# A change to a kernel

A Trainium2 kernel in raw Bass. Each change is traced through the code before it is run; then its result is given, and at the end why.

## The inputs

From the reference program:

~~~python
D_MODEL = 2048
BATCH = 1
SEQ = 256
DEPTH = 1
D_POOL = D_MODEL // 2
POOL_WINDOWS = (2, 4, 8, 16)
POOL_GROUPS = len(POOL_WINDOWS)
POOL_GW = D_POOL // POOL_GROUPS
D_HGRN = D_MODEL // 2
HGRN_HEAD_DIM = 128
HGRN_HEADS = D_HGRN // HGRN_HEAD_DIM
CHUNK = 64
D_IN = D_POOL + 4 * D_HGRN + 2 * D_MODEL
D_FF = ((8 * D_MODEL // 3 + 127) // 128) * 128
CONV_WIDTH = 3
PLE_DIM = 256
EPS = 1e-6
kernel_name = "hybrid_pool_hgrn2_gated_block"
_drawn_inputs = setup_inputs
def setup_inputs(seed: int = 0) -> dict:
    key = jax.random.key(seed)
    ks = jax.random.split(key, 24)
    f32 = jnp.float32
    def nrm(k, shape, scale):
        return jax.random.normal(k, shape, f32) * scale
    L = DEPTH
    return {
        "x": nrm(ks[0], (BATCH, SEQ, D_MODEL), 1.0),
        "p": nrm(ks[1], (DEPTH, BATCH, SEQ, PLE_DIM), 1.0),
        "ln_mix_w": 1.0 + nrm(ks[2], (L, D_MODEL), 0.02),
        "w_in": nrm(ks[3], (L, D_MODEL, D_IN), D_MODEL ** -0.5),
        "pool_mix_w": nrm(ks[4], (L, POOL_GROUPS, POOL_GW, POOL_GW), POOL_GW ** -0.5),
        "pool_scale": 1.0 + nrm(ks[5], (L, D_POOL), 0.02),
        "hgrn_lb_logits": nrm(ks[6], (DEPTH + 1, D_HGRN), 0.1),
        "hgrn_norm_w": 1.0 + nrm(ks[7], (L, D_HGRN), 0.02),
        "w_branch_a": nrm(ks[8], (L, D_POOL, D_MODEL), D_POOL ** -0.5),
        "w_branch_b": nrm(ks[9], (L, D_HGRN, D_MODEL), D_HGRN ** -0.5),
        "w_out": nrm(ks[10], (L, D_MODEL, D_MODEL), D_MODEL ** -0.5),
        "ln_ffn_w": 1.0 + nrm(ks[11], (L, D_MODEL), 0.02),
        "w_up": nrm(ks[12], (L, D_MODEL, 2 * D_FF), D_MODEL ** -0.5),
        "conv_w": nrm(ks[13], (L, CONV_WIDTH, 2 * D_FF), CONV_WIDTH ** -0.5),
        "conv_b": nrm(ks[14], (L, 2 * D_FF), 0.01),
        "w_down": nrm(ks[15], (L, D_FF, D_MODEL), D_FF ** -0.5),
        "ln_ple_w": 1.0 + nrm(ks[16], (L, D_MODEL), 0.02),
        "w_ple_gate": nrm(ks[17], (L, D_MODEL, D_MODEL), D_MODEL ** -0.5),
        "w_ple": nrm(ks[18], (L, PLE_DIM, D_MODEL), PLE_DIM ** -0.5),
        "ln_final_w": 1.0 + nrm(ks[19], (D_MODEL,), 0.02),
    }
def setup_inputs(seed=0):
    import zlib
    import numpy as np
    out = dict(_drawn_inputs(seed))
    spreads = {}
    factors = {'ln_mix_w': 3.473,
     'pool_scale': 59.1,
     'hgrn_norm_w': 78.232,
     'ln_ffn_w': 14.316,
     'conv_b': 27.988,
     'ln_ple_w': 200.0,
     'ln_final_w': 24.504,
     'w_ple_gate': 22.832,
     'p': 8.0,
     'w_ple': 8.0}
    for name, (base, spread) in spreads.items():
        noise = np.random.default_rng([zlib.crc32(name.encode()), seed]).standard_normal(out[name].shape)
        drawn = base * np.exp(spread * noise) if base else spread * noise
        out[name] = __import__('jax').numpy.asarray(drawn.astype(out[name].dtype))
    for name, factor in factors.items():
        out[name] = (out[name] * factor).astype(out[name].dtype)
    return out
~~~

## The kernel

This version passes the check below. Parts that the changes do not touch are left out, as marked.

~~~python
from contextlib import ExitStack
import concourse.bass as bass
import numpy as np
from concourse import mybir
ALU = mybir.AluOpType
ACT = mybir.ActivationFunctionType
AX_X = mybir.AxisListType.X
F32 = mybir.dt.float32
F32R = mybir.dt.float32r
I32 = mybir.dt.int32
P = 128
SEQ = 256
# ... lines 13 to 23 left out
KF = D_FF // P
PLE = 256
EPS = 1e-6
NCOL = 512
# ... lines 28 to 36 left out
RING = 4
LEAD = RING - 1
UK = KD // 2
UB = D_POOL // P // 2
UD = (KF + 1) // 2
NUP = (D_FF + FW - 1) // FW
MIX = 10 * UK
WOUT = MIX + NQ * 2 * (UK + UB)
UP = WOUT + NQ * UK
DOWN = UP + NUP * UK
GATE = DOWN + NQ * UD
UNITS = GATE + NQ * (UK + 1)
# ... lines 49 to 69 left out
def out_unit(p, i, a=0):
    return WOUT + 2 * UK * p + OUT_ORDER.index((i, a))
# ... lines 72 to 75 left out
    return UP + UK * (j + 1)
def down_slot(n):
# ... lines 78 to 84 stand in the diff
N_OUTS = sum(map(len, OUT_AT))
SEVENS = ([gate_unit(n, i) for n in range(1, NQ) for i in GATES_AT] + [out_unit(p, i) for p in range(2) for i in OUT_AT[p]]
          + [down_unit(p, i) for p in range(2) for i in SEVEN_AT[p]])
SEVEN = {u: q for q, u in enumerate(SEVENS)}
OUT_FORMS = [2, 4, 3]
DOWN_FORMS = len(GATES_AT) + len(OUT_FORMS)
FORM = ([f for n in range(1, NQ) for f in range(len(GATES_AT))] + [len(GATES_AT) + OUT_FORMS.index(i) for p in range(2) for i in OUT_AT[p]]
# ... lines 92 to 94 left out
SUMS_AT.update((WOUT + at, len(GATES_AT) + f) for f, at in enumerate([-12, -9, 12]))
SUMS_AT.update((max(u - 4, DOWN + UK), FORM[q]) for u, q in SEVEN.items() if u >= DOWN)
FIRST_FORM_AT = min(s for s in SUMS_AT if s >= DOWN)
# ... lines 98 to 103 stand in the diff
    return gate_slot(n) + 1
def chunk_end(c):
# ... lines 106 to 134 left out
AUX = {name: a for a, (_, name) in enumerate(AUX_USES)}
# ... lines 136 to 152 left out
SPLIT_TB = 3
# ... lines 154 to 156 left out
def plus(base, per, it):
    return base if it is None else it * per + base
def build(nc, x, x_t, p_t, vecs, convs, w_in, pool_mix_w, w_branch_a, w_branch_b, w_out, w_up, w_down,
          w_ple_gate, w_ple, ln_final_w, ident_c, levels_c, counts_c, out):
    with ExitStack() as ctx:
        def sem(name):
            return ctx.enter_context(nc.semaphore(name))
        def sb(name, shape, dt=F32, where=ctx):
            return where.enter_context(nc.sbuf_tensor(name, shape, dt))
# ... lines 166 to 190 left out
        raw = sb("raw", [P, RING, 2, NCOL])
        w_hi = sb("w_hi", [P, RING, 2, NCOL], F32R)
        w_lo = sb("w_lo", [P, RING, 2, NCOL], F32R)
# ... lines 194 to 234 left out
        ffn = ExitStack()
        aT_hi = sb("aT_hi", [P, KF, SEQ], F32R, ffn)
        aT_lo = sb("aT_lo", [P, KF, SEQ], F32R, ffn)
# ... lines 238 to 243 left out
        up_tmp.close()
        w_sums = sb("w_sums", [P, 4, NCOL], F32, ffn)
# ... lines 246 to 251 stand in the diff
        last = ExitStack()
        lnf = sb("lnf", [P, D], F32, last)
# ... lines 254 to 257 left out
        last.close()
        main = ctx.enter_context(nc.psum_tensor("main", [P, 2, TB, NCOL], F32))
        aux = ctx.enter_context(nc.psum_tensor("aux", [P, 2, 2 * NCOL], F32))
# ... lines 261 to 266 stand in the diff
        raw_half = [sem(f"raw_half{r}") for r in range(RING)]
        junk_set, first_hi, hi_half, lo_half = map(sem, ("junk_set", "first_hi", "hi_half", "lo_half"))
        sq_part, sum_part = sem("sq_part"), sem("sum_part")
        const_in, vec_in, conv_in, tok_in, late_in, p_in, lnf_in, out_done = map(
            sem, ("const_in", "vec_in", "conv_in", "tok_in", "late_in", "p_in", "lnf_in", "out_done"))
        lb_ready, scan_keep_set, half_set = map(sem, ("lb_ready", "scan_keep_set", "half_set"))
        xT_hi_ready, xT_ready = map(sem, ("xT_hi_ready", "xT_ready"))
        tok_ready = sem("tok_ready")
        qT_ready, sig_f, gate_lin, gate_f, log_f, b_ready = map(
            sem, ("qT_ready", "sig_f", "gate_lin", "gate_f", "log_f", "b_ready"))
        arg_ready, dec_ready, qk_ready = map(sem, ("arg_ready", "dec_ready", "qk_ready"))
        arg_part = sem("arg_part")
        sc_zero, sc_ready, scX_ready = map(sem, ("sc_zero", "sc_ready", "scX_ready"))
        v_ready, g_sig, g_ready = map(sem, ("v_ready", "g_sig", "g_ready"))
        o_ready, o_sq, o_sum, o_ms, o_root, o_rstd, o_gated, o_normed = map(
            sem, ("o_ready", "o_sq", "o_sum", "o_ms", "o_root", "o_rstd", "o_gated", "o_normed"))
        obT_hi_ready, obT_ready = map(sem, ("obT_hi_ready", "obT_ready"))
        pad_set, uT_ready, sums_ready, means_ready, dT_ready, yaT_hi_ready, yaT_ready = map(
            sem, ("pad_set", "uT_ready", "sums_ready", "means_ready", "dT_ready", "yaT_hi_ready", "yaT_ready"))
        mixw_hi_ready, dT_hi_ready, mixw_lo_ready, dT_lo_ready = map(
            sem, ("mixw_hi_ready", "dT_hi_ready", "mixw_lo_ready", "dT_lo_ready"))
        gates_ready, gated, m_ready, mT_hi_ready, mT_ready = map(
            sem, ("gates_ready", "gated", "m_ready", "mT_hi_ready", "mT_ready"))
        x_new, sq_ready, ms_sum, ms_ready, root_ready, rstd_ready = map(
            sem, ("x_new", "sq_ready", "ms_sum", "ms_ready", "root_ready", "rstd_ready"))
        z_half, z_read, z_ready, conv0, conv1, conv2, sig_u, prod_u, act_ready, aT_hi_ready, aT_ready = map(
            sem, ("z_half", "z_read", "z_ready", "conv0", "conv1", "conv2", "sig_u", "prod_u", "act_ready", "aT_hi_ready", "aT_ready"))
        pT_hi_ready, pT_ready, sig_ready, emb_ready, y_pre = map(
            sem, ("pT_hi_ready", "pT_ready", "sig_ready", "emb_ready", "y_pre"))
        w_diffs, w_summed, w_sums_hi_ready, w_sums_ready, w_sums_done = map(
            sem, ("w_diffs", "w_summed", "w_sums_hi_ready", "w_sums_ready", "w_sums_done"))
        a_joined, a_sum_part, a_summed, a_sums_hi_ready, a_sums_ready = map(
            sem, ("a_joined", "a_sum_part", "a_summed", "a_sums_hi_ready", "a_sums_ready"))
        x2_turned, copied, combined = map(sem, ("x2_turned", "copied", "combined"))
        m_turned, gate_sums = sem("m_turned"), sem("gate_sums")
        gate_done, ple_done, end_sq, base_sum, base_ready, end_ms, end_root, end_rstd = map(
            sem, ("gate_done", "ple_done", "end_sq", "base_sum", "base_ready", "end_ms", "end_root", "end_rstd"))
        y_low, y_high = sem("y_low"), sem("y_high")
        newton = sem("newton")
# ... lines 306 to 308 left out
        w_up_v, w_down_v, w_pg_v, w_ple_v = map(row_tiles, (w_up, w_down, w_ple_gate, w_ple))
        def aux_flat(name):
            return aux[:, AUX[name] % 2, :]
        def aux_blocks(name, n=4):
# ... lines 313 to 318 stand in the diff
            if C_MIX <= c < C_WOUT and (c - C_MIX) % 4 >= 2:
                return aux[:, 1 - (c - C_MIX) % 2, tb * NCOL:tb * NCOL + width]
# ... lines 321 to 349 left out
        def width_of(u, it):
            return 2 * LAST_FW if it is None and UP <= u < UP + UK else NCOL
# ... lines 352 to 370 left out
        block = ctx.enter_context(nc.Block())
        @block.sync
# ... lines 373 to 379 stand in the diff
                slot_split(u)
                n = min(2, w.shape[1] - k)
                sp.dma_start(raw[:, u % RING, 0:n, :], w[:, k:k + n, col:col + NCOL]).then_inc(raw_full[u % RING], 32)
            def up_unit(u, k, col, width, it=None):
                def src(c):
                    at = slice(c, c + width) if it is None else bass.ds(it * (2 * FW) + c, width)
                    return w_up_v[:, k:k + 2, at]
                slot_split(u, it)
                sp.dma_start(raw[:, u % RING, :, 0:width], src(col)).then_inc(raw_full[u % RING], 16)
                sp.dma_start(raw[:, u % RING, :, width:2 * width], src(D_FF + col)).then_inc(raw_full[u % RING], 16)
            x_v = x[0].rearrange("(b p) n -> p b n", p=P)
            def x_piece(i):
                at = slice(KD + 2 * i * SEQ if i else 0, KD + 2 * (i + 1) * SEQ)
                sp.dma_start(x_all[:, at], x_t[:, at]).then_inc(x_in[i], 16)
            def x_tok_piece(u):
                if u in X_TOK_AT:
                    n = X_TOK_AT.index(u)
                    sp.wait_ge(w_sums_done, 2 * N_GATES)
                    sp.dma_start(x_tok[:, :, cols(n)], x_v[:, :, cols(n)]).then_inc(tok_in, 16)
            def half_rows(u):
                slot_split(u)
                at = slice(PROJ[0], PROJ[0] + NCOL)
                if u:
                    sp.dma_start(raw[:, u % RING, 0, :], w_in_v[:, 2 * u, at]).then_inc(raw_half[u % RING], 16)
                sp.dma_start(raw[:, u % RING, 1, :], w_in_v[:, 2 * u + 1, at]).then_inc(raw_full[u % RING], 32)
# ... lines 405 to 409 left out
            for u in range(UK, MIX):
                rows(u, w_in_v, 2 * (u % UK), PROJ[u // UK])
                if u == 14:
                    sp.dma_start(convT[:], convs).then_inc(conv_in, 16)
                    sp.dma_start(levels[:], levels_c).then_inc(late_in, 16)
                    sp.dma_start(counts[:], counts_c).then_inc(late_in, 16)
                    sp.dma_start(mixw[:].rearrange("p g a n -> p (g a) n"),
# ... lines 417 to 438 left out
            with sp.Fori(0, UP_PAIRS) as it:
# ... lines 440 to 442 left out
            u = DOWN
            for p in range(2):
                for i in range(UD):
                    for a in range(2):
                        rows(u, w_down_v, 2 * i, (2 * p + a) * NCOL)
                        u += 1
            for n in range(NQ):
                for i in range(UK):
                    rows(u, w_pg_v, 2 * i, n * NCOL)
                    u += 1
                    if n == 0 and i == 5:
                        sp.wait_ge(units_done, GATE)
                        sp.dma_start(p_raw[:], p_t).then_inc(p_in, 16)
                        sp.dma_start(lnf[:], ln_final_w.rearrange("(a n) -> a n", a=1).to_broadcast([P, D])).then_inc(lnf_in, 16)
# ... lines 457 to 459 left out
            def send(tb, at):
                sp.dma_start(out_v[:, tb, at], x_tok[:, tb, at]).then_inc(out_done, 16)
            sp.wait_ge(y_high, 2)
            send(0, slice(2 * NCOL, D))
            sp.wait_ge(y_low, 1)
            send(0, slice(0, 2 * NCOL))
            sp.wait_ge(y_high, 3)
            send(1, cols(2))
            sp.wait_ge(y_low, 2)
            send(1, cols(0))
            sp.wait_ge(y_high, 4)
            send(1, cols(3))
            sp.wait_ge(y_low, 3)
            send(1, cols(1))
            sp.wait_ge(out_done, 16 * 6)
        @block.tensor
        def _(pe):
# ... lines 477 to 522 left out
            def row_tile(u, c, i, n, hi, lo, k, a, tb, width=NCOL, tiles=2):
# ... lines 524 to 526 left out
                wh = w_hi[:, u % RING, a, 0:width]
                wl = w_lo[:, u % RING, a, 0:width]
                first, end = i == 0 and a == 0, i == n - 1 and a == tiles - 1
                pe.matmul(acc, th, wh, start=first, stop=False)
# ... lines 531 to 537 stand in the diff
                mm.then_inc(units_done, 1)
            def first_row_tile():
                wh, wl = w_hi[:, 0, 0, :], w_lo[:, 0, 0, :]
# ... lines 541 to 551 left out
            def first_unit():
                first_row_tile()
                pe.wait_ge(xT_ready, 2)
                pe.wait_ge(lo_full, 1)
                for tb in range(TB):
                    mm = row_tile(0, 0, 0, UK, xT_hi, xT_lo, 0, 1, tb)
                mm.then_inc(units_done, 1)
# ... lines 559 to 579 left out
                return aT_hi[:, k, tb * P:(tb + 1) * P], aT_lo[:, k, tb * P:(tb + 1) * P]
            def act_sum(q, k):
# ... lines 582 to 593 stand in the diff
                        mm = triple(down_acc(2 * p + a, tb), *act_block(2 * i + t, tb), *ring_tile(u, t),
                                    start=i == 0 and t == 0, stop=2 * i + t == KF - 1)
                mm.then_inc(units_done, 1)
# ... lines 597 to 603 stand in the diff
                            pe.wait_ge(xT_ready, 4 * (2 * NQ + 2))
                        else:
# ... lines 606 to 611 left out
                mm.then_inc(units_done, 1)
            def down_sums(u, p, i, half):
                q = SEVEN[u]
                first, end = i == SEVEN_AT[p][0], i == SEVEN_AT[p][-1]
# ... lines 616 to 621 left out
                    mm = triple(down_acc(2 * p, 1), *act_block(2 * i + 1, 1), *sum_tile(q, 3), start=False, stop=False)
                mm.then_inc(w_sums_done, 1)
# ... lines 624 to 630 stand in the diff
                                    start=i == 0 and t == 0, stop=i == UK - 1 and t == 1)
                mm.then_inc(units_done, 1)
# ... lines 633 to 639 stand in the diff
                    triple(gate_product(0), *x_block_t(2 * i, 0), *ring_tile(u, 0), start=first, stop=end)
                    mm = triple(main[:, 0, 0, :], *x_block_t(2 * i + 1, 0), *ring_tile(u, 1), start=False, stop=False)
# ... lines 642 to 644 left out
                mm.then_inc(units_done, 1)
# ... lines 646 to 658 left out
            def m_block_t(k, tb):
                return mT_hi[:, k, tb * P:(tb + 1) * P], mT_lo[:, k, tb * P:(tb + 1) * P]
# ... lines 661 to 667 stand in the diff
                            pe.wait_ge(xT_ready, 4 * (NQ + 2))
                        else:
# ... lines 670 to 675 left out
                mm.then_inc(units_done, 1)
# ... lines 677 to 689 left out
            def turn_x2(n):
                pe.wait_ge(x_new, 2 * (NQ + n + 1))
                for b in range(4):
                    for tb in range(TB):
# ... lines 694 to 700 stand in the diff
                    pe.wait_ge(x_new, 2 * (NQ - 1))
                def long_rows():
                    for a in range(2):
                        k = 2 * i + a
                        for b in range(blocks):
                            mm = pe.matmul(up_acc(j, b), w_hi[:, u % RING, a, b * P:(b + 1) * P],
                                           xT[:, k, :, :].rearrange("p h t -> p (h t)"), start=(k == 0), stop=(k == KD - 1))
                    return mm
                def short_rows():
                    for a in range(2):
                        k = 2 * i + a
                        for b in range(blocks):
                            mm = pe.matmul(up_acc(j, b)[:, 0:SEQ], w_lo[:, u % RING, a, b * P:(b + 1) * P], xT[:, k, 0, :],
# ... lines 714 to 721 left out
                mm.then_inc(units_done, 1)
# ... lines 723 to 823 left out
            for c in range(C_MIX):
                for i in range(c == 0, UK):
                    if c == 0:
# ... lines 827 to 831 left out
                        pe.wait_ge(lo_full, i + 1)
                        for tb in range(TB):
                            mm = row_tile(u, c, i, UK, xT_hi, xT_lo, 2 * i, 1, tb)
                        mm.then_inc(units_done, 1)
# ... lines 836 to 838 left out
            for n in range(NQ):
# ... lines 840 to 862 left out
                for k, (hi, lo) in enumerate(((yaT_hi, yaT_lo), (obT_hi, obT_lo))):
# ... lines 864 to 898 left out
            u = DOWN
            for p in range(2):
# ... lines 901 to 904 left out
                for i in range(UD):
                    if p == 0:
                        pe.wait_ge(aT_ready, min(i + 2, NUP))
                    for a in range(2):
                        if i in SEVEN_AT[p]:
# ... lines 910 to 917 left out
            for n in range(NQ):
                c = C_GATE + 2 * n
                for i in range(UK if n < NQ - 1 else UK - SPLIT_TB):
# ... lines 921 to 927 left out
                    chunk_unit(u, c + 1, 0, 1, pT_hi, pT_lo, 0)
                    u += 1
# ... lines 930 to 943 stand in the diff
                    mm.then_inc(ple_done, 1)
                    continue
                for b in range(2):
# ... lines 947 to 949 left out
                    for a in range(2):
                        wh, wl = (w[:, (u + SPLIT_TB) % RING, a, b * FW:(b + 1) * FW] for w in (w_hi, w_lo))
# ... lines 952 to 957 left out
        def _(ac):
            def split_hi(u, it=None):
# ... lines 960 to 965 stand in the diff
                if it is None and u - 1 in SEVEN:
                    ac.activation(w_hi[:, u % RING, 1, :], raw[:, u % RING, 1, :], ACT.Copy).then_inc(hi_full, 1)
                    return
                ac.activation(w_hi[:, u % RING, :, 0:w], raw[:, u % RING, :, 0:w], ACT.Copy).then_inc(hi_full, 1)
            def store(c, dst, norm, done, func=ACT.Copy):
                chunk_done(ac, c)
                ac.wait_ge(rstd_ready, norm + 1)
                for tb in range(TB):
                    ac.activation(dst(tb), main_acc(c, tb), func, scale=rstd[:, norm, tb:tb + 1]).then_inc(done, 1)
            def x_hi(i):
                ac.wait_ge(x_in[i], 16)
                for k in (2 * i, 2 * i + 1):
                    ac.activation(xT_hi[:, k, :], x_raw[:, k, :], ACT.Copy, scale=ln_mix[:, k:k + 1]).then_inc(xT_hi_ready, 1)
            def hi_blocks(name, dst, first, vec, done):
# ... lines 980 to 985 left out
                for b in range(4):
                    ac.activation(dst[:, first + b, :], src[:, b, :], ACT.Copy,
                                  scale=vecT[:, vec + b:vec + b + 1]).then_inc(done, 1)
            def half_hi(u):
                ac.wait_ge(raw_half[u % RING], 16 * (u // RING + 1))
                if u >= RING:
                    ac.wait_ge(units_done, u - RING + 1)
                ac.activation(w_hi[:, u % RING, 0, :], raw[:, u % RING, 0, :], ACT.Copy).then_inc(hi_half, 1)
                ac.wait_ge(raw_full[u % RING], 32 * (u // RING + 1))
                ac.activation(w_hi[:, u % RING, 1, :], raw[:, u % RING, 1, :], ACT.Copy).then_inc(hi_full, 1)
# ... lines 996 to 1004 left out
            def decay(g, l):
                ac.wait_ge(arg_ready, STEPS * g + l + 1)
                e = dec[:, l % 2, :]
                if l == 0:
                    ac.activation(dec[:, 1, :], e, ACT.Exp, scale=-1.0)
# ... lines 1010 to 1023 left out
            def hgrn(g, s):
# ... lines 1025 to 1029 left out
                if s == (STORE0 + 2, END[4] + 3)[g]:
# ... lines 1031 to 1033 left out
                    ac.activation(qT[:], aux_blocks(f"qT{g}"), ACT.Copy).then_inc(qT_ready, 1)
# ... lines 1035 to 1037 left out
                if s == END[c + 1] + 2:
                    aux_arrived(ac, f"fT{g}")
                    ac.activation(kT[:], aux_blocks(f"fT{g}"), ACT.Sigmoid, scale=-1.0).then_inc(sig_f, 1)
# ... lines 1041 to 1055 left out
                if s == level_slot(g, LAST) + 4:
                    aux_arrived(ac, f"prod{g}.{LAST}")
                    src = aux_flat(f"prod{g}.{LAST}")[:, 0:NCOL].rearrange("p (h t) -> p h t", h=4)
                    ac.activation(scX[:], src, ACT.Copy).then_inc(scX_ready, 1)
                if s == PV[g] + 1:
                    aux_arrived(ac, f"pv{g}")
                    ac.activation(dec[:, 0, :], aux_flat(f"pv{g}"), ACT.Copy).then_inc(o_ready, 1)
            def pool_branch(g, s):
                if s == END[8 + g] + 4:
                    ac.wait_ge(late_in, 16 * 3)
                    ac.activation(mixw_hi[:, 2 * g:2 * g + 2], mixw[:, 2 * g:2 * g + 2], ACT.Copy).then_inc(mixw_hi_ready, 1)
                if s == END[8 + g] + 6 + g:
# ... lines 1068 to 1070 left out
                    ac.activation(dT_hi[:], dT[:], ACT.Copy).then_inc(dT_hi_ready, 1)
# ... lines 1072 to 1074 left out
                if s == END[8 + g] + 2:
# ... lines 1076 to 1078 left out
                    ac.activation(uT[:, 0, :, PAD:], aux_blocks(f"uT{g}"), ACT.Copy).then_inc(uT_ready, 1)
            def up_post(j, i, it=None):
                nf = 2 if j else 1
                f0 = lambda f: slice(f, f + 1) if it is None else bass.ds(it * 4 + f, 1)
                if i == 0:
                    chunk_done(ac, C_UP + j, it)
                    ac.activation(z[:, 0:2 * nf, :], up_acc(j, slice(0, 2 * nf))[:, :, SEQ:NCOL], ACT.Copy).then_inc(z_half, 1)
                if i == 1:
                    ac.wait_ge(z_ready, plus(j + 1, 2, it))
                    for b in range(2 * nf):
                        f = up_tile(j) + b % nf + KF * (b // nf)
                        last_op = ac.activation(cv[:, b, :], z[:, b, :], ACT.Identity,
                                                scale=convT[:, 2, f0(f)], bias=convT[:, 3, f0(f)])
                    last_op.then_inc(conv0, 1)
                if i == 4:
                    ac.wait_ge(conv2, plus(j + 1, 2, it))
                    ac.activation(act_sig[:, 0:nf, :], cv[:, 0:nf, :], ACT.Sigmoid).then_inc(sig_u, 1)
                if i == 6:
                    ac.wait_ge(act_ready, plus(j + 1, 2, it))
                    k = slice(up_tile(j), up_tile(j) + nf) if it is None else bass.ds(it * 4 + up_tile(j), nf)
                    ac.activation(aT_hi[:, k, :], act[:, 0:nf, :], ACT.Copy).then_inc(aT_hi_ready, 1)
            def sums_hi(q, part):
                if part == 0:
# ... lines 1102 to 1104 left out
                    ac.activation(form_parts(q)[0].rearrange("p k t -> p (k t)"), a_sums[:].rearrange("p k t -> p (k t)"),
                                  ACT.Copy).then_inc(a_sums_hi_ready, 1)
                else:
# ... lines 1108 to 1111 left out
                    ac.activation(sums_parts(q)[0][:, 2 * half:2 * half + 2, :], w_sums[:, 2 * half:2 * half + 2, :],
                                  ACT.Copy).then_inc(w_sums_hi_ready, 1)
            def merged_hi(n):
                ac.wait_ge(m_turned, n + 1)
                ac.activation(mT_hi[:, 4 * n:4 * n + 4, :], m_blocks(), ACT.Copy).then_inc(mT_hi_ready, 1)
            def slot(s):
# ... lines 1118 to 1132 left out
                for n in range(1, NQ):
                    if s == GATES_COMBINE_AT[n] - 1:
# ... lines 1135 to 1137 left out
                        ac.activation(w_sums[:, 0, :], gate_product(0), ACT.Copy).then_inc(copied, 1)
                    for k, sig in enumerate((sig_a, sig_b)):
                        if s == merge_slot(n, k) + 2:
                            for tb in range(TB):
                                ac.wait_ge(gate_sums, 4 * (n - 1) + 2 * k + tb + 1)
                                ac.activation(sig[:, tb, :], sig[:, tb, :], ACT.Sigmoid,
                                              scale=rstd[:, 0, tb:tb + 1]).then_inc(gates_ready, 1)
                for p in range(2):
                    if s == OUT_COMBINE_AT[p] - 1:
                        done = 2 * (N_GATES + sum(map(len, OUT_AT[:p + 1])))
                        ac.wait_ge(w_sums_done, done)
                        ac.wait_ge(w_sums_ready, done)
                        ac.activation(w_sums[:, 0, :], gate_product(0), ACT.Copy).then_inc(copied, 1)
                    if s == COMBINE_AT[p] - 1:
                        ac.wait_ge(w_sums_done, 2 * N_SEVEN[p])
                        ac.wait_ge(w_sums_ready, 2 * N_SEVEN[p])
                        ac.activation(w_sums[:, 0, :], product(p, 0), ACT.Copy).then_inc(copied, 1)
# ... lines 1155 to 1191 left out
                if UP + UK <= s < UP + 2 * UK or DOWN <= s < DOWN + UK:
                    up_post((s - UP) // UK - 1, s % UK)
                if s == P_T + 1:
                    ac.wait_ge(p_in, 16)
                    ac.activation(pT_hi[:], p_raw[:], ACT.Copy).then_inc(pT_hi_ready, 1)
            ac.dma_start(raw[:, 0, 0, :], w_in_v[:, 0, PROJ[0]:PROJ[0] + NCOL]).then_inc(raw_half[0], 16)
# ... lines 1198 to 1201 left out
            ac.activation(w_hi[:, 0, 1, :], raw[:, 0, 1, :], ACT.Copy).then_inc(hi_full, 1)
# ... lines 1203 to 1215 left out
            for s in range(DOWN, UNITS - SPLIT_TB):
                slot(s)
            def end_gate(tb):
# ... lines 1219 to 1221 left out
                ac.activation(sig_g[:, tb, :], main_acc(C_GATE + 2 * NQ - 2, tb), ACT.Sigmoid,
                              scale=rstd[:, 2, tb:tb + 1]).then_inc(sig_ready, 1)
            def end_square(tb, b, count):
# ... lines 1225 to 1228 left out
                at = slice((NQ - 1) * NCOL, D) if b is None else slice((NQ - 1) * NCOL + b * FW, (NQ - 1) * NCOL + (b + 1) * FW)
                ac.activation(junk[:, 0:at.stop - at.start], x_tok[:, tb, at], ACT.Square,
                              accum_out=ssq_end[:, tb, b or 0:(b or 0) + 1]).then_inc(end_sq, 1)
            def end_scale(tb, at):
                ac.activation(x_tok[:, tb, at], x_tok[:, tb, at], ACT.Copy, scale=rstd[:, 3, tb:tb + 1]).then_inc(y_low, 1)
# ... lines 1234 to 1242 left out
            end_scale(1, cols(0))
            end_scale(1, cols(1))
# ... lines 1245 to 1251 stand in the diff
                if it is None and u - 1 in SEVEN:
                    dve.tensor_tensor(w_lo[:, u % RING, 1, :], raw[:, u % RING, 1, :], w_hi[:, u % RING, 1, :].bitcast(F32),
                                      ALU.subtract).then_inc(lo_full, 1)
                    return
                dve.tensor_tensor(w_lo[:, u % RING, :, 0:w], raw[:, u % RING, :, 0:w], w_hi[:, u % RING, :, 0:w].bitcast(F32),
                                  ALU.subtract).then_inc(lo_full, 1)
            def half_lo(u):
                dve.wait_ge(hi_half, u)
                dve.tensor_tensor(w_lo[:, u % RING, 0, :], raw[:, u % RING, 0, :], w_hi[:, u % RING, 0, :].bitcast(F32),
                                  ALU.subtract).then_inc(lo_half, 1)
                dve.wait_ge(hi_full, u + 1)
                dve.tensor_tensor(w_lo[:, u % RING, 1, :], raw[:, u % RING, 1, :], w_hi[:, u % RING, 1, :].bitcast(F32),
                                  ALU.subtract).then_inc(lo_full, 1)
            def sum_rows(q):
# ... lines 1266 to 1268 left out
                dve.tensor_tensor(x_raw[:, 0:4, :], x_raw[:, 0:4, :], x_raw[:, 4 * q:4 * q + 4, :], ALU.add).then_inc(sum_part, 1)
                if q == 3:
                    for n in (2, 1):
                        dve.wait_ge(sum_part, 5 - n)
                        dve.tensor_tensor(x_raw[:, 0:n, :], x_raw[:, 0:n, :], x_raw[:, n:2 * n, :], ALU.add).then_inc(sum_part, 1)
# ... lines 1274 to 1290 left out
            def rsqrt(ms, first, tmp, dst, done):
                step(dve.tensor_tensor(tmp, first, first, ALU.mult))
                step(dve.scalar_tensor_tensor(out=tmp, in0=tmp, scalar=-0.5, in1=ms, op0=ALU.mult, op1=ALU.mult))
                dve.scalar_tensor_tensor(out=dst, in0=tmp, scalar=1.5, in1=first, op0=ALU.add, op1=ALU.mult).then_inc(done, 1)
            def mean_square(norm):
# ... lines 1296 to 1298 left out
                dve.tensor_scalar(st[:, 1, :], st[:, 2, :], 1.0 / D, EPS, ALU.mult, ALU.add).then_inc(ms_ready, 1)
# ... lines 1300 to 1302 left out
            def exponents(g, l):
# ... lines 1304 to 1325 left out
                else:
# ... lines 1327 to 1335 left out
                    dve.tensor_tensor(ev[:, :, 0, :], ev[:, :, 0, :], end1, ALU.add)
                    dve.tensor_tensor(ev[:, :, 2, :], bv[:, :, 2, :], end2, ALU.add).then_inc(arg_ready, 1)
# ... lines 1338 to 1363 left out
            def hgrn(g, s):
                c = 4 * g
                if s == END[c + 1] + 2:
                    dve.wait_ge(sig_f, 2 * (g + 1))
                    for h in range(4):
                        lb, oml = (lbT[:, k, 4 * g + h:4 * g + h + 1] for k in range(2))
                        dve.tensor_scalar(kT[:, h, :], kT[:, h, :], oml, None, ALU.mult)
                        last_op = dve.tensor_scalar(bT[:, h, :], bT[:, h, :], oml, lb, ALU.mult, ALU.add)
# ... lines 1372 to 1374 left out
                if s == END[c + 1] + 4:
                    dve.wait_ge(log_f, g + 1)
                    dve.wait_ge(scan_keep_set, 2)
                    for h in range(4):
                        for tb in range(TB):
                            b = bT[:, h, in_time(tb)]
                            last_op = dve.tensor_tensor_scan(b, scan_keep[:], b, 0.0, ALU.mult, ALU.add)
# ... lines 1382 to 1398 left out
                if s == PV[g] + 1:
# ... lines 1400 to 1404 left out
                    dve.tensor_scalar(nrm[:, 1, :], nrm[:, 2, :], 1.0 / P, EPS, ALU.mult, ALU.add).then_inc(o_ms, 1)
# ... lines 1406 to 1414 left out
            def window_sums(g, step):
# ... lines 1416 to 1425 left out
                dve.tensor_tensor(dst[:, :, PAD:], src[:, :, PAD:], src[:, :, PAD - d:PAD - d + SEQ], ALU.add).then_inc(sums_ready, 1)
# ... lines 1427 to 1445 left out
            def up_post(j, i, it=None):
                nf = 2 if j else 1
                f0 = lambda f: slice(f, f + 1) if it is None else bass.ds(it * 4 + f, 1)
                if i == 0:
                    dve.wait_ge(z_half, plus(j + 1, 2, it))
                    zs, acc = z[:, 0:2 * nf, :], up_acc(j, slice(0, 2 * nf))
                    dve.tensor_tensor(zs, acc[:, :, 0:SEQ], zs, ALU.add).then_inc(z_read, 1)
# ... lines 1453 to 1555 left out
            def combine(p, part, out=False):
# ... lines 1557 to 1559 left out
                def add(out, a, b):
# ... lines 1561 to 1590 left out
            def slot(s):
# ... lines 1592 to 1640 left out
                if s == 10:
                    dve.wait_ge(lb_ready, 2)
                    dve.tensor_scalar(lbT[:, 1, :], lbT[:, 0, :], -1.0, 1.0, ALU.mult, ALU.add).then_inc(lb_ready, 1)
                if s == MS_AT + 1:
                    aux_arrived(dve, "ms")
                    dve.tensor_scalar(st[:, 1, :], aux_flat("ms")[:, 0:TB], 1.0 / D, EPS, ALU.mult, ALU.add).then_inc(ms_ready, 1)
# ... lines 1647 to 1672 left out
                for n in range(NQ):
# ... lines 1674 to 1679 left out
                    if s == merge_slot(n, 3):
# ... lines 1681 to 1683 left out
                        dve.tensor_tensor(m_tok[:], sig_a[:], sig_b[:], ALU.add).then_inc(m_ready, 1)
                    for norm, c, at, name, vec in ((1, C_WOUT + n, out_slot(n), f"x1T{n}", "ln_ffn"),
                                                   (2, C_DOWN + n, down_slot(n), f"x2T{n}", "ln_ple")):
                        if s == at:
                            if norm == 2:
                                chunk_done(dve, c)
                                dve.wait_ge(combined, combines[0])
                                for tb in range(TB):
                                    dve.tensor_tensor(x_tok[:, tb, cols(n)], down_acc(n, tb), x_tok[:, tb, cols(n)],
                                                      ALU.add).then_inc(x_new, 1)
# ... lines 1694 to 1699 left out
                    if s == ple_slot(n) and n < NQ - 1:
# ... lines 1701 to 1704 left out
                        for tb in range(TB):
                            dve.wait_ge(emb_ready, 2 * n + tb + 1)
                            dve.tensor_tensor(x_tok[:, tb, cols(n)], x_tok[:, tb, cols(n)], sig_g[:, tb, :], ALU.add).then_inc(x_new, 1)
# ... lines 1708 to 1712 left out
                    if s == ple_slot(n) + 3 and n == NQ - 2:
# ... lines 1714 to 1716 left out
                        dve.tensor_scalar(base[:, 1, :], base[:, 0, :], 1.0 / D, EPS, ALU.mult, ALU.add).then_inc(base_ready, 1)
                if s == UP:
                    dve.wait_ge(conv_in, 16)
                if UP + UK <= s < UP + 2 * UK or DOWN <= s < DOWN + UK:
# ... lines 1721 to 1726 left out
            dve.tensor_copy(w_hi[:, 0, 0, :], raw[:, 0, 0, :]).then_inc(first_hi, 1)
            dve.wait_ge(first_hi, 1)
            dve.tensor_tensor(w_lo[:, 0, 0, :], raw[:, 0, 0, :], w_hi[:, 0, 0, :].bitcast(F32), ALU.subtract).then_inc(lo_half, 1)
            x_lo(0)
            dve.wait_ge(hi_full, 1)
            dve.tensor_tensor(w_lo[:, 0, 1, :], raw[:, 0, 1, :], w_hi[:, 0, 1, :].bitcast(F32), ALU.subtract).then_inc(lo_full, 1)
# ... lines 1733 to 1742 left out
            for s in range(DOWN, UNITS - SPLIT_TB):
                slot(s)
            def end_embed(tb, at, count, ple):
# ... lines 1746 to 1749 left out
                dve.tensor_tensor(xs, xs, sig, ALU.add).then_inc(x_new, 1)
            def end_mean(tb, b, src, dst, count, done):
                dve.wait_ge(end_sq, count)
                dve.scalar_tensor_tensor(out=dst, in0=ssq_end[:, tb, b:b + 1], scalar=1.0 / D, in1=src,
                                         op0=ALU.mult, op1=ALU.add).then_inc(done, 1)
# ... lines 1755 to 1784 left out
        def _(pool):
# ... lines 1786 to 1820 left out
            def product(j, nf, it=None):
                pool.wait_ge(conv2, plus(j + 1, 1, it))
                pool.tensor_tensor(act[:, 0:nf, :], cv[:, 0:nf, :], cv[:, nf:2 * nf, :], ALU.mult).then_inc(prod_u, 1)
            root(1)
# ... lines 1825 to 1830 stand in the diff
                power(st[:, 1, tb:tb + 1], st[:, 0, tb:tb + 1], end_root)
_INS = ["w_in", "pool_mix_w", "w_branch_a", "w_branch_b", "w_out", "w_up", "w_down", "w_ple_gate", "w_ple", "ln_final_w"]
def laid_out(inputs):
# ... lines 1834 to 1849 left out
    return (np.eye(P, dtype=np.float32), np.concatenate(masks, 1).astype(np.float32),
            np.broadcast_to(np.asarray(counts, np.float32), (P, 4, PAD)))
# ... lines 1852 to 1858 stand in the diff
        a = np.ascontiguousarray(a)
        arrays[f"in_{name}"] = a
# ... lines 1861 to 1865 left out
~~~

## The check

Each version is built for the chip and then run in the instruction-level simulator with its race detector on. The run must end, and the outputs must be finite and agree with the reference within bounds. A version can fail by a data race, a semaphore race, a deadlock, NaN or inf, wrong values, a read of memory that it has not written, or a refusal by the build. The simulator fills memory that was never written with NaN and refuses most reads of bytes that still belong to an earlier tile.

## Change 1, to the kernel above

~~~diff
--- before.py
+++ after.py
@@ -78,7 +78,7 @@
     return DOWN + 2 * UD * (n // 2) + 2 * UD - 1 + n % 2
 def down_unit(p, i, a=0):
     return DOWN + 2 * UD * p + 2 * i + a
-SEVEN_AT = ((5, 8, 11, 14, 17), (5, 8, 11, 14, 17))
+SEVEN_AT = ((5, 7, 10, 12, 15, 17), (3, 5, 8, 10, 12, 15, 17))
 GATES_AT = (1, 3, 5)
 OUT_AT = ((2, 4), (3,))
 N_GATES = len(GATES_AT) * (NQ - 1)
@@ -98,6 +98,9 @@
 N_SEVEN = [N_GATES + N_OUTS + len(SEVEN_AT[0]), len(SEVENS)]
 COMBINED_OUT = 4 * (NQ - 1)
 COMBINED0 = COMBINED_OUT + 16
+LO_BY_DMA = [down_unit(p, i, 1) for p in range(2) for i in range(6 - 2 * p, 20) if i not in SEVEN_AT[p]]
+def lo_split(u):
+    return u + 1 - sum(v <= u for v in LO_BY_DMA)
 def gate_slot(n):
     return GATE + (UK + 1) * n + UK
 def ple_slot(n):
@@ -246,6 +249,7 @@
         a_sums = sb("a_sums", [P, 2, SEQ], F32, ffn)
         a_sums_hi = sb("a_sums_hi", [P, 2, 4, P], F32R, ffn)
         a_sums_lo = sb("a_sums_lo", [P, 2, 4, P], F32R, ffn)
+        w_lo_more = sb("w_lo_more", [P, 2, 2, NCOL], F32R, ffn)
         ffn.close()
         w_sums_hi, w_sums_lo = (xT[:, KD // 2 + 4 * k:KD // 2 + 4 * (k + 1), :, :].rearrange("p k h t -> p (k h t)")
                                 .rearrange("p (a n) -> p a n", n=NCOL) for k in range(2))
@@ -261,6 +265,7 @@
         raw_full = [sem(f"raw_full{r}") for r in range(RING)]
         hi_full = sem("hi_full")
         lo_full = sem("lo_full")
+        hi_negated, lo_added = sem("hi_negated"), [sem(f"lo_added{r}") for r in range(2)]
         units_done = sem("units_done")
         aux_ready = sem("aux_ready")
         x_in = [sem(f"x_in{i}") for i in range(UK)]
@@ -313,6 +318,12 @@
             return aux[:, AUX[name] % 2, 0:n * SEQ].rearrange("p (b t) -> p b t", t=SEQ)
         def aux_arrived(eng, name, it=None):
             eng.wait_ge(aux_ready, plus(AUX[name] + 1, 2, it))
+        def lo_arrived(eng, u, it=None):
+            if it is None and u in LO_BY_DMA:
+                k = LO_BY_DMA.index(u)
+                eng.wait_ge(lo_added[k % 2], 16 * (k // 2 + 1))
+            else:
+                eng.wait_ge(lo_full, plus(lo_split(u), 2 * UK, it))
         def chunk_done(eng, c, it=None):
             eng.wait_ge(units_done, plus(chunk_end(c), 2 * UK, it))
         def main_acc(c, tb, width=NCOL):
@@ -373,7 +384,10 @@
         def _(sp):
             def slot_split(u, it=None):
                 if u >= RING:
-                    sp.wait_ge(lo_full, plus(u - RING + 1, 2 * UK, it))
+                    if it is None and u - RING in LO_BY_DMA:
+                        sp.wait_ge(hi_full, u - RING + 1)
+                    else:
+                        lo_arrived(sp, u - RING, it)
                 if u - RING in SEVEN and it is None:
                     sp.wait_ge(w_summed, 2 * (SEVEN[u - RING] + 1))
             def rows(u, w, k, col):
@@ -531,7 +545,7 @@
                 pe.matmul(acc, th, wl, start=False, stop=False)
                 return pe.matmul(acc, tl, wh, start=False, stop=end)
             def unit(u, c, i, n, hi, lo, k, it=None, width=NCOL, tiles=2):
-                pe.wait_ge(lo_full, plus(u + 1, 2 * UK, it))
+                lo_arrived(pe, u, it)
                 for a in range(tiles):
                     for tb in range(TB):
                         mm = row_tile(u, c, i, n, hi, lo, k, a, tb, width, tiles)
@@ -582,12 +596,13 @@
                 hi, lo = form_parts(FORM[q])
                 return hi[:, k, :], lo[:, k, :]
             def ring_tile(u, t):
-                return w_hi[:, u % RING, t, :], w_lo[:, u % RING, t, :]
+                low = w_lo_more[:, LO_BY_DMA.index(u) % 2, t, :] if u in LO_BY_DMA else w_lo[:, u % RING, t, :]
+                return w_hi[:, u % RING, t, :], low
             def sum_tile(q, t):
                 hi, lo = sums_parts(q)
                 return hi[:, t, :], lo[:, t, :]
             def down_plain(u, p, i, a):
-                pe.wait_ge(lo_full, u + 1)
+                lo_arrived(pe, u)
                 tiles = min(2, KF - 2 * i)
                 for t in range(tiles):
                     for tb in range(TB):
@@ -597,7 +612,7 @@
             def down_seven(u, p, i, a):
                 q = SEVEN[u - a]
                 first, end = i == SEVEN_AT[p][0], i == SEVEN_AT[p][-1]
-                pe.wait_ge(lo_full, u + 1)
+                lo_arrived(pe, u)
                 if a == 0:
                     if first:
                         if p:
@@ -624,7 +639,7 @@
             def x_block_t(k, tb):
                 return xT_hi[:, k, tb * P:(tb + 1) * P], xT_lo[:, k, tb * P:(tb + 1) * P]
             def gate_plain(u, i, a):
-                pe.wait_ge(lo_full, u + 1)
+                lo_arrived(pe, u)
                 for t in range(2):
                     for tb in range(TB):
                         mm = triple(main[:, a, tb, :], *x_block_t(2 * i + t, tb), *ring_tile(u, t),
@@ -633,7 +648,7 @@
             def gate_seven(u, n, i, a):
                 q = SEVEN[u - a]
                 first, end = i == GATES_AT[0], i == GATES_AT[-1]
-                pe.wait_ge(lo_full, u + 1)
+                lo_arrived(pe, u)
                 if a == 0:
                     if first:
                         pe.wait_ge(gated, 4 * n)
@@ -661,7 +676,7 @@
             def out_seven(u, p, i, a):
                 q = SEVEN[u - a]
                 first, end = i == OUT_AT[p][0], i == OUT_AT[p][-1]
-                pe.wait_ge(lo_full, u + 1)
+                lo_arrived(pe, u)
                 if a == 0:
                     if first:
                         if p:
@@ -694,7 +709,7 @@
                         mm = pe.transpose(x2_blocks(n)[:, b, tb * P:(tb + 1) * P], x_block(n)(b, tb), ident[:])
                 mm.then_inc(x2_turned, 1)
             def up_rows(j, u, i, it=None, blocks=4):
-                pe.wait_ge(lo_full, plus(u + 1, 2 * UK, it))
+                lo_arrived(pe, u, it)
                 if i == 0 and j:
                     pe.wait_ge(z_read, plus(j, 2, it))
                 if i == 0 and j == 0:
@@ -930,14 +945,14 @@
             c = C_GATE + 2 * (NQ - 1)
             for tb in range(TB):
                 for j in range(SPLIT_TB):
-                    pe.wait_ge(lo_full, u + j + 1)
+                    lo_arrived(pe, u + j)
                     for a in range(2):
                         i = UK - SPLIT_TB + j
                         mm = row_tile(u + j, c, i, UK, xT_hi, xT_lo, 2 * i, a, tb)
                 mm.then_inc(gate_done, 1)
                 if tb == 0:
                     main_released(c - 1)
-                pe.wait_ge(lo_full, u + SPLIT_TB + 1)
+                lo_arrived(pe, u + SPLIT_TB)
                 if tb == 0:
                     for a in range(2):
                         mm = row_tile(u + SPLIT_TB, c + 1, 0, 1, pT_hi, pT_lo, 0, a, tb)
@@ -960,6 +975,11 @@
                 if u >= UNITS:
                     return
                 ac.wait_ge(raw_full[u % RING], plus(32 * (u // RING + 1), 32 * (2 * UK // RING), it))
+                if it is None and u in LO_BY_DMA:
+                    k = LO_BY_DMA.index(u)
+                    if k > 1:
+                        ac.wait_ge(units_done, LO_BY_DMA[k - 2] + 1)
+                    ac.activation(w_lo_more[:, k % 2], raw[:, u % RING], ACT.Copy, scale=-1.0).then_inc(hi_negated, 1)
                 if u >= RING:
                     ac.wait_ge(units_done, plus(u - RING + 1, 2 * UK, it))
                 w = width_of(u, it)
@@ -1245,7 +1265,7 @@
         @block.vector
         def _(dve):
             def split_lo(u, it=None):
-                if u >= UNITS:
+                if u >= UNITS or (it is None and u in LO_BY_DMA):
                     return
                 dve.wait_ge(hi_full, plus(u + 1, 2 * UK, it))
                 w = width_of(u, it)
@@ -1825,6 +1845,11 @@
             product(0, 1)
             with pool.Fori(0, NUP - 1) as it:
                 product(1, 2, it)
+            for k, u in enumerate(LO_BY_DMA):
+                p, i = divmod((u - DOWN) // 2, UD)
+                pool.wait_ge(hi_negated, k + 1)
+                pool.dma_start(w_lo_more[:, k % 2], w_down_v[:, 2 * i:2 * i + 2, (2 * p + 1) * NCOL:(2 * p + 2) * NCOL],
+                               accum_op=ALU.add).then_inc(lo_added[k % 2], 16)
             root(2)
             for tb in range(TB):
                 pool.wait_ge(end_ms, tb + 1)
@@ -1852,7 +1877,7 @@
 def kernel(**inputs):
     import concourse.bacc as bacc
     from concourse.bass_utils import run_bass_kernel_spmd
-    nc = bacc.Bacc("TRN2", target_bir_lowering=False, num_devices=1)
+    nc = bacc.Bacc("TRN2", target_bir_lowering=False, num_devices=1, dynamic_dma_scratch_size=8192)
     arrays, args = {}, []
     constants = dict(zip(("ident_c", "levels_c", "counts_c"), shape_constants()))
     for name, a in list(laid_out(inputs).items()) + [(n, inputs[n]) for n in _INS] + list(constants.items()):
~~~

### Trace

1. Hunks in order.
- `SEVEN_AT` grows to six and seven entries; `SEVENS`, `SUMS_AT`, `N_SEVEN` follow.
- `LO_BY_DMA` and `lo_split` are new: a unit list and an adjusted `lo_full` count.
- `w_lo_more`, [128, 2, 2, 512] F32R in `ffn`, is new.
- Semaphores `hi_negated` and `lo_added[0..1]` are new.
- `lo_arrived` chooses between `lo_added` and `lo_full`.
- `slot_split` waits `hi_full` for listed units.
- PE waits in `unit`, `down_plain`, `down_seven`, `gate_plain`, `gate_seven`, `out_seven`, `up_rows` and the end part become `lo_arrived`.
- `ring_tile` takes the low part from `w_lo_more` for listed units.
- `split_hi` writes the negated copy before the `w_hi` copy.
- `split_lo` skips listed units.
- The pool queue issues accumulating DMAs.
- `dynamic_dma_scratch_size=8192` is set.

2. Numbers. D_FF = 5504, KF = 43, UD = 22, UK = 8, NQ = 4, so MIX = 80, WOUT = 176, UP = 208, DOWN = 384, GATE = 472, UNITS = 508. `down_unit(p, i, 1)` = 385 + 44p + 2i. For p = 0, i runs 6..19 without (7, 10, 12, 15, 17): units 397, 401, 403, 407, 411, 413, 417, 421, 423. For p = 1, i runs 4..19 without (5, 8, 10, 12, 15, 17): 437, 441, 443, 447, 451, 455, 457, 461, 465, 467. There are 19. All are second halves (a = 1) of plain pairs, and all lie below GATE.

3. Does `lo_split` match what the vector queue increments? The vector queue skips exactly the listed units. Unit 396 gives 397 - 0 = 397; unit 398 gives 399 - 1 = 398; the final 507 gives 508 - 19 = 489. Units inside a loop are below 397 and subtract nothing. The counts agree.

4. Is the arithmetic of the low part right? ScalarE writes `w_lo_more[:, k % 2]` from `raw` with `scale=-1.0`, the negated rounded value, and the DMA adds `w_down_v[:, 2 * i:2 * i + 2, (2 * p + 1) * NCOL:(2 * p + 2) * NCOL]`. For u = 397: (397 - 384) // 2 = 6, divmod(6, 22) = (0, 6), rows 12 and 13, columns 512..1023, the same as `rows(u, w_down_v, 2 * i, (2 * p + a) * NCOL)` with a = 1. For u = 467: 83 // 2 = 41, divmod (1, 19), rows 38 and 39, columns 1536..2047. All rows are below 43. The Trainium skill's DMA page ties accumulate and cast during DMA to GpSimd issue, and the DMA is issued there.

5. Can the two `lo_added` semaphores be met by the wrong DMA? DMA k and k + 2 share one. DMA k + 2 waits `hi_negated` >= k + 3, and that negation waits `units_done` >= `LO_BY_DMA[k - 2] + 1` in its own index, so PE has consumed unit k, hence already met its `lo_added` wait. Alternate slots use separate semaphores. That wait also orders the overwrite of `w_lo_more` after PE's reads. Closed.

6. Does the added ScalarE wait deadlock? The smallest distance between listed unit k and k - 2 is 6 (for example 417 and 411, or 443 and 437). The existing wait demands u - 3 units done; the new one demands at most u - 5. It is weaker, so no new cycle follows from it. The pool loop stands after all up products and before `root(2)`; its predecessors do not depend on the listed down units.

7. Is `raw` released safely? For a listed u - RING, the sync queue waits `hi_full` >= u - RING + 1. Only ScalarE reads that `raw` slot; both copies are on one strict FIFO queue and `hi_full` sits on the second one. The DMA reads DRAM rather than `raw`. Seven units are never listed, so the `w_summed` wait stays relevant as before.

8. Space and reuse. `w_lo_more` takes 2 * 2 * 512 * 4 = 8192 bytes per partition. The smaller DMA scratch setting accompanies it; the whole total and the tensors of `up_tmp` are left out. `lnf`, which may reuse `ffn` bytes, is loaded after `units_done` >= GATE = 472, beyond 467.

9. The denser sevens: p = 0 starts at unit 394 as before; p = 1 starts at 428 + 6 = 434 rather than 438. Could the p = 0 combine come too late for it? The vector queue itself waits `combined` >= `combines[0]` at `down_slot(0)` = 384 + 43 = 427, ahead of slot 434. Form slots are 392, 394, 400, 404, 410, 414, then 430, 434, 440, 444, 450, 454, 458: distinct. The waits on the form buffers are left out.

10. What does PE's `lo_arrived(pe, u)` guarantee for a listed unit? `down_plain` then calls `ring_tile(u, t)`, which reads both `w_hi[:, u % RING, t, :]` and `w_lo_more`. Previously `lo_full` came from `split_lo`, which does `dve.wait_ge(hi_full, plus(u + 1, 2 * UK, it))`; so the removed wait also covered `w_hi`.

Now take u = 397, k = 0. ScalarE: waits `raw_full[1]`, writes `w_lo_more[:, 0]` and increments `hi_negated` to 1; then waits `units_done` >= 394; then writes `w_hi[:, 1]`, incrementing `hi_full` to 398. Pool waits only `hi_negated` >= 1 and issues the DMA. PE waits `lo_added[0]` >= 16. The chain reaching PE begins at the negation, which precedes the `w_hi` write on ScalarE. It carries no information about that later write.

11. Does another edge cover it? PE's preceding unit 396 waits `lo_full` >= 397, whose vector instruction waited `hi_full` >= 397, units through 396 only. The next, 398, comes after PE's reads. The sync queue's `hi_full` wait for slot reuse reaches PE only through unit 401's load. `aT_ready` at most reaches min(i + 2, 22) and stems from the up phase. The sums form that PE waits for at 395 is rounded on ScalarE ahead of its `w_hi` copy for 397, and the one at 399 comes after PE's reads. In `down_plain` the printed body holds no `hi_full` wait. The caller's lines 910 to 917 are left out, but the passing code had no use for one there.

12. Middle and last: u = 437 (k = 9) waits `lo_added[1]` >= 80, and u = 467 (k = 18) waits `lo_added[0]` >= 160; both again prove only the negation. The DMA's roughly 2 µs usually lets the `w_hi` copy finish first, so values may well be right, yet time is not an order.

13. Weighing: counts, addresses, slot reuse and semaphores close. The unordered pair, the ScalarE write of `w_hi[:, u % RING]` against the PE matmul read for every listed unit, stays open on every schedule. The forecast is a data race reported at the first listed unit, with the left-out space total and form waits as lesser uncertainties.

Verdict before the run: it fails with a data race (chance of passing: 13 in 100).

### Result

The version failed with a data race.

~~~text
RaceCondition: Single-core race (core 0)
READ(w_hi) without proper synchronization with prior op WRITE(w_hi) which is Activation instruction #742, but this READ is only synchronized with Activation instructions through #741.
Prior Instruction I-7744 : ACT Activation wait:S[units_done]>=394 out=[dt.float32r@w_hi_set+1024:[[4096, 128], [1, 1024]]] in=[dt.float32@raw_set+1024:[[4096, 128], [1, 1024]], 0, 1, 0] func=ActivationFunctionType.Copy  update:S[hi_full]++1
Current Instruction I-4880 :  PE Matmult wait:S[lo_added0]>=16 out=[dt.float32@main_set+1024:[[2048, 128], [1, 512]]] in=[dt.float32r@w_hi_set+1024:[[4096, 128], [1, 512]], dt.float32r@aT_hi_set+3072:[[11008, 128], [1, 128]]] start_tensor_calc=False stop_tensor_calc=False tile_size=(128, 128) tile_position=(0, 0) 
~~~

## Trying a fix

Steps 10 and 11 found it: for unit 397, `lo_added0` at 16 proves Activation #741, the negated copy, while #742 writes `w_hi` at offset 1024, slot 1. `lo_arrived` must also wait `hi_full` at u + 1, which covers all 19 listed units.

~~~diff
--- before.py
+++ after.py
@@ -322,4 +322,5 @@
             if it is None and u in LO_BY_DMA:
                 k = LO_BY_DMA.index(u)
+                eng.wait_ge(hi_full, u + 1)
                 eng.wait_ge(lo_added[k % 2], 16 * (k // 2 + 1))
             else:
~~~

ScalarE raises `hi_full` once per unit, on the `w_hi` copy, so u + 1 orders that copy before PE's reads. ScalarE itself waits only for `units_done` at u - 3, so no cycle arises, and its increments come in order. No space is added. Left open are the denser sevens, whose form and combine waits are left out, any left-out `lo_full` count past unit 397, and the values of the accumulated low part. Chance of passing: 77 in 100.

The patched version passed the check.

The run confirms that `eng.wait_ge(hi_full, u + 1)` orders the `w_hi` copies, and the counts and form waits that the forecast left open hold in the check; the patched version was not run on a chip. It cures the fault and gives up no part of the change. The forecast's "ScalarE itself waits only for `units_done` at u - 3" is false: `split_hi` also waits `raw_full` and, for a listed unit with k > 1, `units_done` >= `LO_BY_DMA[k - 2] + 1`.

## Why change 1 failed

In the kernel before the change PE waited `lo_full`, which `split_lo` increments after `dve.wait_ge(hi_full, ...)`; that wait carried the `w_hi` write to PE. `split_lo` now skips listed units. The deciding rule comes from the code and the message, and the Trainium skill's overview agrees that engines synchronize only through semaphores.

On a chip the order is missing too, but the DMA's latency and PE's work on units 394 to 396 probably let the copy finish first. Harm is possible, not certain (not run).

The trace in hindsight. The forecast before the first run was right, by the real cause; steps 10 and 11 decided it.

Step 9 is false in one number: "440, 444, 450, 454, 458". The unit for i = 12 in p = 1 is 428 + 24 = 452, so its slot is 448. The slots remain distinct.

Steps 8 and 9 left the space total and form-buffer waits open on omitted lines, and step 11 rested partly on omitted caller lines. The message confirms that no edge covers the pair, and the patched version's pass settles the remaining doubts for the check only.

To carry over. When a consumer's wait is replaced by one on a new producer chain, list every buffer that the old wait covered through other waits, and check that the new chain or another wait of the consumer orders each of those writes before its reads, here `w_hi` as well as the low part.
